# A change to a kernel

A Trainium2 kernel in Tile for eight cores. Each change is traced through the code before it is run; then its result is given, and at the end why.

## The inputs

From the reference program:

~~~python
D_MODEL = 1024
BATCH = 1
SEQ = 1024
DEPTH = 1
N_MIXERS = 2
EPS = 1e-6
GDN_QK_HEADS = 8
GDN_V_HEADS = 16
GDN_HEAD_DIM = 128
GDN_CONV = 4
GDN_CHUNK = 64
GDN_QK_W = GDN_QK_HEADS * GDN_HEAD_DIM
GDN_V_W = GDN_V_HEADS * GDN_HEAD_DIM
GDN_CONV_W = 2 * GDN_QK_W + GDN_V_W
GDN_IN = GDN_CONV_W + GDN_V_W + 2 * GDN_V_HEADS
NSA_HEADS = 16
NSA_GROUPS = 4
NSA_HPG = NSA_HEADS // NSA_GROUPS
NSA_HEAD_DIM = 64
NSA_CMP_LEN = 32
NSA_CMP_STRIDE = 16
NSA_SLC_LEN = 64
NSA_TOP_K = 8
NSA_WINDOW = 512
NSA_QBLOCK = 128
NSA_Q_W = NSA_HEADS * NSA_HEAD_DIM
NSA_KV_W = NSA_GROUPS * NSA_HEAD_DIM
NSA_IN = 2 * NSA_Q_W + 6 * NSA_KV_W + 3 * NSA_HEADS
REL_BUCKETS = 32
REL_MAX_DIST = 128
NEG_INF = -1e30
kernel_name = 'hybrid_gdn_nsa_adaln'
_drawn_inputs = setup_float32
def setup_float32(seed: int = 0) -> dict:
    key = jax.random.key(0)
    ks = jax.random.split(key, 20)
    n_a = (DEPTH + N_MIXERS - 1) // N_MIXERS
    n_b = DEPTH // N_MIXERS
    nrm = lambda k, shape, scale: jax.random.normal(k, shape, jnp.float32) * scale
    dt = jnp.exp(jax.random.uniform(ks[7], (n_a, GDN_V_HEADS), jnp.float32, math.log(1e-3), math.log(1e-1)))
    return {
        'x': nrm(ks[0], (BATCH, SEQ, D_MODEL), 1.0),
        'c': nrm(ks[1], (BATCH, D_MODEL), 1.0),
        'ada_w': nrm(ks[2], (DEPTH, D_MODEL, 3 * D_MODEL), D_MODEL ** -0.5),
        'ada_b': nrm(ks[3], (DEPTH, 3 * D_MODEL), 0.01),
        'norm_g': 1.0 + nrm(ks[4], (DEPTH, D_MODEL), 0.05),
        'gdn_w_in': nrm(ks[5], (n_a, D_MODEL, GDN_IN), D_MODEL ** -0.5),
        'gdn_conv_w': nrm(ks[6], (n_a, GDN_CONV, GDN_CONV_W), GDN_CONV ** -0.5),
        'gdn_a_log': jnp.log(jax.random.uniform(ks[8], (n_a, GDN_V_HEADS), jnp.float32, 1.0, 16.0)),
        'gdn_dt_bias': dt + jnp.log(-jnp.expm1(-dt)),
        'gdn_norm_w': 1.0 + nrm(ks[9], (n_a, GDN_HEAD_DIM), 0.05),
        'gdn_w_out': nrm(ks[10], (n_a, GDN_V_W, D_MODEL), GDN_V_W ** -0.5),
        'nsa_w_in': nrm(ks[11], (n_b, D_MODEL, NSA_IN), D_MODEL ** -0.5),
        'nsa_cmp_pos': nrm(ks[12], (n_b, 2, NSA_CMP_LEN, NSA_HEAD_DIM), 0.1),
        'nsa_cmp_w1': nrm(ks[13], (n_b, 2, NSA_CMP_LEN * NSA_HEAD_DIM, NSA_HEAD_DIM), (NSA_CMP_LEN * NSA_HEAD_DIM) ** -0.5),
        'nsa_cmp_w2': nrm(ks[14], (n_b, 2, NSA_HEAD_DIM, NSA_HEAD_DIM), NSA_HEAD_DIM ** -0.5),
        'nsa_w_out': nrm(ks[15], (n_b, NSA_Q_W, D_MODEL), NSA_Q_W ** -0.5),
        'rel_bias': nrm(ks[16], (REL_BUCKETS, NSA_HEADS), 0.5),
        'final_g': 1.0 + nrm(ks[17], (D_MODEL,), 0.05),
    }
def setup_float32(seed=0):
    import zlib
    import numpy as np
    out = dict(_drawn_inputs(seed))
    spreads = {}
    factors = {'ada_b': 5.087}
    for name, (base, spread) in spreads.items():
        noise = np.random.default_rng([zlib.crc32(name.encode()), seed]).standard_normal(out[name].shape)
        drawn = base * np.exp(spread * noise) if base else spread * noise
        out[name] = jnp.asarray(drawn.astype(out[name].dtype))
    for name, factor in factors.items():
        out[name] = (out[name] * factor).astype(out[name].dtype)
    return out
def setup_inputs():
    return {k: jnp.asarray(v).astype(jnp.bfloat16) for k, v in setup_float32(0).items()}
~~~

## The kernel

This version passes the check below.

~~~python
import concourse.bass as bass
import concourse.tile as tile
from concourse import mybir
from concourse.kernels.custom_comms.mesh import tile_mesh_allgather_device, tile_mesh_alltoall_device
BF = mybir.dt.bfloat16
F16 = mybir.dt.float16
F = mybir.dt.float32
ALU = mybir.AluOpType
AF = mybir.ActivationFunctionType
CORES = ("core_a", "core_b", "hbm")
GROUPS = [list(range(8))]
PIECES = [(0, 256), (256, 256), (512, 256), (768, 256)]
NQ = 4
EPS = 1e-6
def input_shard_spec():
    return {"ada_w": (None, None, CORES), "ada_b": (None, CORES)}
def kernel(tc, ins, outs):
    nc = tc.nc
    V, A, P, T = nc.vector, nc.scalar, nc.gpsimd, nc.tensor
    PE = []
    off = 0
    for s, n in PIECES:
        PE.append((s, n, n // 8, off))
        off += n // 8
    with (
        tc.sbuf_pool(name="const", bufs=1) as cp,
        tc.sbuf_pool(name="work", bufs=2) as wp,
        tc.psum_pool(name="ps", bufs=2) as pp,
        tc.psum_pool(name="ps1", bufs=1) as p1,
    ):
        def run(*gens):
            gens = list(gens)
            while gens:
                for g_ in list(gens):
                    if next(g_, 0) == 0:
                        gens.remove(g_)
        def chain(*gens):
            for g_ in gens:
                yield from g_
        def mmt(name="mm"):
            return pp.tile([128, 512], F, name=name, tag="mm")
        def gt(name="g"):
            return p1.tile([128, 512], F, name=name, tag="g")
        misc = p1.tile([128, 512], F, name="misc")
        def sct(w, n):
            if w == "B":
                return misc[:, 0:256]
            return p1.tile([128, n], F, name="sc" + w, tag="sc" + w)
        def ivx():
            return misc[:, 256:512]
        def tpt(name="tp"):
            return p1.tile([128, 1024], BF, name=name, tag="tp")
        def ivt(q):
            return p1.tile([128, 512], F, name="iv", tag=f"iv{q % 2}")
        x = ins["x"][0]
        st = cp.tile([19, 128], BF, name="st")
        st2 = cp.tile([25, 128], BF, name="st2")
        ada = cp.tile([128, 8, 384], BF, name="ada")
        nc.scalar.dma_start(out=ada[:], in_=ins["ada_w"][0].rearrange("(k p) c -> p k c", p=128))
        pid = nc.sync.partition_id()
        nc.scalar.dma_start(out=st[0:8, :], in_=ins["c"][0].rearrange("(k p) -> k p", p=128))
        nc.scalar.dma_start(out=st[16:19, :], in_=ins["ada_b"][0].rearrange("(k p) -> k p", p=128))
        nc.scalar.dma_start(out=st[8:16, :], in_=ins["norm_g"][0].rearrange("(k p) -> k p", p=128))
        xs = cp.tile([128, 1024], BF, name="xs")
        for (s, n, tk, o) in PE:
            nc.sync.dma_start(out=xs[o:o + tk, :], in_=x[bass.ds(pid * tk + s, tk), :])
        W = cp.tile([128, 8, 772], BF, name="W")
        win = ins["gdn_w_in"][0].rearrange("(k p) c -> p k c", p=128)
        cw = ins["gdn_conv_w"][0]
        nc.sync.dma_start(out=W[:, :, 128:256], in_=win[:, :, bass.ds(pid * 128 + 1024, 128)])
        nc.sync.dma_start(out=W[:, :, 0:128], in_=win[:, :, bass.ds(pid * 128, 128)])
        nc.sync.dma_start(out=st2[12:16, :], in_=cw[:, bass.ds(pid * 128 + 1024, 128)])
        nc.sync.dma_start(out=st2[8:12, :], in_=cw[:, bass.ds(pid * 128, 128)])
        nc.sync.dma_start(out=W[:, :, 256:512], in_=win[:, :, bass.ds(pid * 256 + 2048, 256)])
        nc.sync.dma_start(out=st2[16:20, :], in_=cw[:, bass.ds(pid * 256 + 2048, 128)])
        nc.sync.dma_start(out=st2[20:24, :], in_=cw[:, bass.ds(pid * 256 + 2176, 128)])
        nc.sync.dma_start(out=st2[24:25, :], in_=ins["gdn_norm_w"][:, :])
        nc.sync.dma_start(out=st2[0:8, :], in_=ins["final_g"][:].rearrange("(k p) -> k p", p=128))
        with nc.allow_non_contiguous_dma(reason="four columns"):
            nc.sync.dma_start(out=W[:, :, 768:770], in_=win[:, :, bass.ds(pid * 2 + 6144, 2)])
            nc.sync.dma_start(out=W[:, :, 770:772], in_=win[:, :, bass.ds(pid * 2 + 6160, 2)])
        al = cp.tile([128, 4], BF, name="al")
        nc.sync.dma_start(out=al[:, 0:2], in_=ins["gdn_a_log"][0:1, bass.ds(pid * 2, 2)].broadcast_to([128, 2]))
        nc.sync.dma_start(out=al[:, 2:4], in_=ins["gdn_dt_bias"][0:1, bass.ds(pid * 2, 2)].broadcast_to([128, 2]))
        nc.sync.dma_start(out=W[:, :, 512:768], in_=win[:, :, bass.ds(pid * 256 + 4096, 256)])
        WO = cp.tile([128, 16, 1024], BF, name="WO")
        wov = ins["gdn_w_out"][0].rearrange("(k p) c -> p k c", p=128)
        ident = cp.tile([128, 128], BF, name="ident")
        ones = cp.tile([128, 128], BF, name="ones")
        nones = cp.tile([128, 128], BF, name="nones")
        tri = cp.tile([128, 128], BF, name="tri")
        onesf = cp.tile([128, 128], F, name="onesf")
        trif = cp.tile([128, 128], F, name="trif")
        mQ = cp.tile([128, 4, 128], BF, name="mQ")
        mA = cp.tile([128, 4, 128], BF, name="mA")
        nhalf = cp.tile([128, 16], F, name="nhalf")
        V.memset(ones[:], 1.0)
        V.memset(nones[:], -1.0)
        V.memset(onesf[:], 1.0)
        V.memset(nhalf[:], -0.5)
        P.affine_select(out=ident[:], in_=ones[:], pattern=[[-1, 128]], base=0, channel_multiplier=1,
                        compare_op=ALU.is_equal, fill=0.0)
        P.affine_select(out=tri[:], in_=ones[:], pattern=[[1, 128]], base=0, channel_multiplier=-1,
                        compare_op=ALU.is_ge, fill=0.0)
        P.affine_select(out=trif[:], in_=onesf[:], pattern=[[1, 128]], base=0, channel_multiplier=-1,
                        compare_op=ALU.is_ge, fill=0.0)
        V.memset(mQ[:], 0.0)
        V.memset(mA[:], 0.0)
        P.affine_select(out=mQ[:], in_=mQ[:], pattern=[[0, 4], [1, 128]], base=0, channel_multiplier=-1,
                        compare_op=ALU.is_ge, fill=-1e30)
        P.affine_select(out=mA[:], in_=mA[:], pattern=[[0, 4], [-1, 128]], base=0, channel_multiplier=1,
                        compare_op=ALU.is_gt, fill=-1e30)
        id64 = cp.tile([128, 4, 64], F16, name="id64")
        masks = cp.tile([128, 3, 64], F16, name="masks")
        bms = []
        for w in (16, 32, 64):
            bm = wp.tile([128, 128 // w, w], BF, name=f"bm{w}", bufs=1)
            P.affine_select(out=bm[:], in_=ones[:].rearrange("p (a b) -> p a b", b=w), pattern=[[-w, 128 // w], [0, w]],
                            base=0, channel_multiplier=1, compare_op=ALU.is_ge, fill=0.0)
            P.affine_select(out=bm[:], in_=bm[:], pattern=[[w, 128 // w], [0, w]], base=w - 1,
                            channel_multiplier=-1, compare_op=ALU.is_ge, fill=0.0)
            bms.append(bm[:].rearrange("p a b -> p (a b)"))
        V.tensor_tensor(out=id64[:, 0, :], in0=ident[:, 0:64], in1=ident[:, 64:128], op=ALU.add)
        V.tensor_copy(id64[:, 1:4, :], id64[:, 0:1, :].broadcast_to([128, 3, 64]))
        for i in range(3):
            V.tensor_tensor(out=masks[:, i, :], in0=bms[i][:, 0:64], in1=bms[i][:, 64:128], op=ALU.add)
        for i in (2, 1):
            V.tensor_tensor(out=masks[:, i, :], in0=masks[:, i, :], in1=masks[:, i - 1, :], op=ALU.subtract)
        sel = cp.tile([128, 4], F, name="sel")
        V.tensor_tensor(out=sel[:], in0=ident[:, 28:32], in1=ident[:, 60:64], op=ALU.add)
        for j in (2, 3):
            V.tensor_tensor(out=sel[:], in0=sel[:], in1=ident[:, 32 * j + 28:32 * j + 32], op=ALU.add)
        tp = tpt()
        T.transpose(tp[:, 0:19], st[:], ident[0:19, 0:19])
        cs = cp.tile([128, 19], F, name="cs")
        V.tensor_copy(cs[:], tp[:, 0:19])
        ct = cp.tile([128, 8], F, name="ct")
        A.activation(ct[:], cs[:, 0:8], AF.Tanh, scale=0.5)
        cond = cp.tile([128, 8], BF, name="cond")
        V.scalar_tensor_tensor(out=cond[:], in0=ct[:], scalar=1.0, in1=cs[:, 0:8], op0=ALU.add, op1=ALU.mult)
        pm = mmt("pm")
        for j in range(3):
            for k in range(8):
                T.matmul(pm[:, j:j + 1], ada[:, k, j * 128:(j + 1) * 128], cond[:, k:k + 1],
                         start=(k == 0), stop=(k == 7))
        modl = cp.tile([128, 3], F, name="modl")
        V.scalar_tensor_tensor(out=modl[:], in0=pm[:, 0:3], scalar=0.5, in1=cs[:, 16:19], op0=ALU.mult, op1=ALU.add)
        mod8 = cp.tile([128, 8, 3], F, name="mod8")
        tile_mesh_allgather_device(tc, mod8[:], modl[:], "R p f -> S p R f", replica_groups=GROUPS)
        sqj = wp.tile([128, 1024], BF, name="sqj", bufs=1)
        xss = cp.tile([128, 1], F, name="xss")
        A.activation(sqj[:], xs[:], AF.Square, accum_out=xss[:])
        xms = cp.tile([128, 1], F, name="xms")
        V.tensor_scalar(out=xms[:], in0=xss[:], scalar1=1.0 / 1024, scalar2=EPS, op0=ALU.mult, op1=ALU.add)
        xr = cp.tile([128, 1], F, name="xr")
        P.tensor_tensor(out=xr[:], in0=xms[:], in1=nhalf[:, 0:1], op=ALU.pow)
        xn = wp.tile([128, 1024], BF, name="xn", tag="yo")
        V.tensor_scalar(out=xn[:], in0=xs[:], scalar1=xr[:], scalar2=None, op0=ALU.mult)
        modf = mod8[:].rearrange("p r j -> p (r j)")
        gs = cp.tile([128, 8], F, name="gs")
        V.scalar_tensor_tensor(out=gs[:], in0=modf[:, 8:16], scalar=1.0, in1=cs[:, 8:16], op0=ALU.add, op1=ALU.mult)
        xl = [cp.tile([128, 8, 32], BF, name=f"xl{q}") for q in range(NQ)]
        tp = tpt()
        for k in range(8):
            T.transpose(tp[:, k * 128:(k + 1) * 128], xn[:, k * 128:(k + 1) * 128], ident[:])
        pwm = mmt("pwm")
        for i in range(12):
            T.matmul(pwm[:], xn[:, 0:128], xn[:, 0:512], start=True, stop=True)
        tpq = tp[:].rearrange("p (k q t) -> p q k t", k=8, q=4)
        for q in range(NQ):
            xm = wp.tile([128, 8, 32], F, name="xm")
            V.tensor_tensor(out=xm[:], in0=tpq[:, q], in1=gs[:].unsqueeze(2).broadcast_to([128, 8, 32]), op=ALU.mult)
            V.tensor_tensor(out=xl[q][:], in0=xm[:], in1=modf[:, 0:8].unsqueeze(2).broadcast_to([128, 8, 32]), op=ALU.add)
        evall = cp.tile([128, NQ, 2048], BF, name="evall")
        ev = [evall[:, q, :].rearrange("p (r k t) -> p r k t", r=8, k=8) for q in range(NQ)]
        with tc.collective(replica_groups=GROUPS, shared_outs=[evall[:, q, :] for q in range(NQ)], sems=NQ) as cc:
            for q in range(NQ):
                cc.remote_dma_broadcast_einops(evall[:, q, :].rearrange("p (r f) -> p r f", r=8),
                                               xl[q][:].rearrange("p k t -> p (k t)"),
                                               remote_sem=cc.sems[q], repeat="R p f -> S p R f")
            for q in range(NQ):
                cc.wait_inc(cc.sems[q], 16, acquire=[evall[:, q, :]])
        for g in range(4):
            V.tensor_copy(WO[0:1, g * 4, 0:1], ev[NQ - 1][0:1, 0, 0, 0:1])
            nc.sync.dma_start(out=WO[:, g * 4:g * 4 + 4, :], in_=wov[:, g * 4:g * 4 + 4, :])
        tp = tpt()
        T.transpose(tp[:, 0:25], st2[:], ident[0:25, 0:25])
        cs2 = cp.tile([128, 25], F, name="cs2")
        V.tensor_copy(cs2[:], tp[:, 0:25])
        cd = cp.tile([128, 16, 128], BF, name="cd")
        for i in range(16):
            V.tensor_scalar(out=cd[:, i, :], in0=ident[:], scalar1=cs2[:, 8 + i:9 + i], scalar2=None, op0=ALU.mult)
        nw = cp.tile([128, 1], F, name="nw")
        V.tensor_scalar(out=nw[:], in0=cs2[:, 24:25], scalar1=0.5, scalar2=None, op0=ALU.mult)
        xT = cp.tile([128, 8, 128], BF, name="xT")
        tp = tpt()
        for k in range(8):
            T.transpose(tp[:, k * 128:(k + 1) * 128], xs[:, k * 128:(k + 1) * 128], ident[:])
        A.copy(xT[:].rearrange("p k i -> p (k i)"), tp[:])
        halo = [None]
        qkv = cp.tile([128, 4, 1024], BF, name="qkv")
        zs = cp.tile([128, 2, 1024], BF, name="zs")
        Ub, T64b = [], []
        for i in range(NQ):
            u = cp.tile([128, 4, 128], F16, name=f"U{i}")
            P.memset(u[:], 0.0)
            Ub.append(u)
            u = cp.tile([64, 4, 64], F16, name=f"T64{i}")
            P.memset(u[:], 0.0)
            T64b.append(u)
        S = []
        for h in range(2):
            s0 = wp.tile([128, 128], BF, name=f"S{h}", tag=f"S{h}")
            V.memset(s0[:], 0.0)
            S.append(s0)
        def proj(q):
            t0 = q * 256
            pre = wp.tile([128, 4, 259], BF, name="pre")
            if q == 0:
                V.memset(pre[:, :, 0:3], 0.0)
            else:
                V.tensor_copy(pre[:, :, 0:3], halo[0][:, :, 256:259])
            halo[0] = pre
            for tp2 in (0, 1, 2):
                ps = mmt("pj")
                for j in range(2):
                    t = tp2 * 2 + j
                    for k in range(8):
                        T.matmul(ps[:, j * 256:(j + 1) * 256], W[:, k, t * 128:(t + 1) * 128], ev[q][:, :, k, :],
                                 start=(k == 0), stop=(k == 7))
                if tp2 < 2:
                    o = pre[:, tp2 * 2:tp2 * 2 + 2, 3:259]
                    A.copy(o, ps[:].rearrange("p (t n) -> p t n", t=2))
                    pc = mmt("pc")
                    for j in range(2):
                        t = tp2 * 2 + j
                        for w in range(4):
                            T.matmul(pc[:, j * 256:(j + 1) * 256], cd[:, t * 4 + w, :],
                                     pre[:, t, w:w + 256], start=(w == 0), stop=(w == 3))
                    dst = qkv[:, tp2 * 2:tp2 * 2 + 2, t0:t0 + 256]
                else:
                    pc = ps
                    dst = zs[:, :, t0:t0 + 256]
                th = wp.tile([128, 512], BF, name="th")
                A.activation(th[:], pc[:], AF.Tanh, scale=0.5)
                V.scalar_tensor_tensor(out=dst, in0=th[:].rearrange("p (t n) -> p t n", t=2), scalar=1.0,
                                       in1=pc[:].rearrange("p (t n) -> p t n", t=2), op0=ALU.add, op1=ALU.mult)
                yield 1
        run(proj(0))
        run(proj(1))
        btq = []
        for q in range(NQ):
            pb = mmt("pb")
            for k in range(8):
                j = k % 4
                T.matmul(pb[32 * j:32 * j + 32, 0:256], W[:, k, 740:772], ev[q][:, :, k, :], start=(k < 4), stop=(k >= 4))
            bt = wp.tile([128, 256], F, name="bt", tag="xm")
            A.copy(bt[:], pb[:, 0:256])
            btq.append(bt)
            if q == 0:
                pba = gt("pba")
            for n in range(2):
                T.matmul(pba[:, (q * 2 + n) * 4:(q * 2 + n) * 4 + 4], bt[:, n * 128:n * 128 + 128], sel[:],
                         start=True, stop=True)
        ba = cp.tile([128, 8, 4], F, name="ba")
        V.tensor_copy(ba[:].rearrange("p n c -> p (n c)"), pba[:, 0:32])
        def sm(name, dt=F):
            return cp.tile([128, 8, 2], dt, name=name)
        def bc2(ap):
            return ap.unsqueeze(1).broadcast_to([128, 8, 2])
        beta, xa, ax, ex, lx, g = sm("beta"), sm("xa"), sm("ax"), sm("ex"), sm("lx"), sm("g")
        A.activation(beta[:], ba[:, :, 0:2], AF.Tanh, scale=0.5)
        V.tensor_scalar(out=beta[:], in0=beta[:], scalar1=0.5, scalar2=0.5, op0=ALU.mult, op1=ALU.add)
        ea = cp.tile([128, 2], F, name="ea")
        A.activation(ea[:], al[:, 0:2], AF.Exp)
        dtb = cp.tile([128, 2], F, name="dtb")
        V.tensor_copy(dtb[:], al[:, 2:4])
        V.tensor_tensor(out=xa[:], in0=ba[:, :, 2:4], in1=bc2(dtb[:]), op=ALU.add)
        A.activation(ax[:], xa[:], AF.Abs)
        A.activation(ex[:], ax[:], AF.Exp, scale=-1.0)
        A.activation(lx[:], ex[:], AF.Ln, bias=1.0)
        V.scalar_tensor_tensor(out=lx[:], in0=xa[:], scalar=0.0, in1=lx[:], op0=ALU.max, op1=ALU.add)
        V.scalar_tensor_tensor(out=g[:], in0=lx[:], scalar=-1.0, in1=bc2(ea[:]), op0=ALU.mult, op1=ALU.mult)
        gfl = g[:].rearrange("p n h -> p (n h)")
        pg = gt("pg")
        T.matmul(pg[:, 0:16], trif[:], gfl, start=True, stop=True)
        T.matmul(pg[:, 16:32], onesf[:], gfl, start=True, stop=True)
        gc = cp.tile([128, 16], F, name="gc")
        V.tensor_copy(gc[:], pg[:, 0:16])
        eg, ed, egt = sm("eg"), sm("ed"), sm("egt")
        fl = lambda t: t[:].rearrange("p n h -> p (n h)")
        A.activation(fl(eg), gc[:], AF.Exp)
        V.tensor_tensor(out=fl(ed), in0=pg[:, 16:32], in1=gc[:], op=ALU.subtract)
        A.activation(fl(ed), fl(ed), AF.Exp)
        A.activation(fl(egt), pg[:, 16:32], AF.Exp)
        R = [{} for _ in range(NQ)]
        def decays(q):
            us = slice(q * 2, q * 2 + 2)
            r = R[q]
            TG = wp.tile([128, 4, 128], F16, name="TG")
            P.tensor_tensor(out=TG[:], in0=tri[:].unsqueeze(1).broadcast_to([128, 4, 128]),
                            in1=g[:, us, :].rearrange("p n h -> p (n h)").unsqueeze(2).broadcast_to([128, 4, 128]),
                            op=ALU.mult)
            TGf = TG[:].rearrange("p u c -> p (u c)")
            pe = gt("pe")
            T.matmul(pe[:], ones[:], TGf, start=True, stop=True)
            egb = wp.tile([128, 512], BF, name="egb")
            A.activation(egb[:], pe[:], AF.Exp)
            yield 1
            pq = gt("pq")
            T.matmul(pq[:], ones[:], TGf, start=True, stop=False)
            for u in range(4):
                T.matmul(pq[:, u * 128:(u + 1) * 128], TG[:, u, :], nones[:], start=False, stop=False)
            T.matmul(pq[:], ident[:], mQ[:].rearrange("p u c -> p (u c)"), start=False, stop=True)
            DQ = wp.tile([128, 2, 2, 128], BF, name="DQ")
            A.activation(DQ[:].rearrange("p n h c -> p (n h c)"), pq[:], AF.Exp)
            yield 1
            pa = gt("pa")
            T.matmul(pa[:], nones[:], TGf, start=True, stop=False)
            for u in range(4):
                T.matmul(pa[:, u * 128:(u + 1) * 128], TG[:, u, :], ones[:], start=False, stop=False)
            T.matmul(pa[:], ident[:], mA[:].rearrange("p u c -> p (u c)"), start=False, stop=True)
            DA = wp.tile([128, 4, 128], BF, name="DA")
            A.activation(DA[:].rearrange("p u c -> p (u c)"), pa[:], AF.Exp)
            r["egb"], r["DQ"], r["DA"] = egb, DQ, DA
            yield 1
        def inv(q):
            t0 = q * 256
            r = R[q]
            egb, DQ, DA = r["egb"], r["DQ"], r["DA"]
            us = slice(q * 2, q * 2 + 2)
            ct_ = lambda name: cp.tile([128, 4, 128], BF, name=f"{name}{q}")
            sq = wp.tile([128, 2, 256], BF, name="sq")
            V.tensor_tensor(out=sq[:], in0=qkv[:, 0:2, t0:t0 + 256], in1=qkv[:, 0:2, t0:t0 + 256], op=ALU.mult)
            pG = gt("pG")
            for n in range(2):
                cs_ = slice(t0 + n * 128, t0 + (n + 1) * 128)
                T.matmul(pG[:, n * 256:(n + 1) * 256], qkv[:, 1, cs_], qkv[:, 0:2, cs_], start=True, stop=True)
            pGv = pG[:].rearrange("p (n t c) -> p n t c", n=2, t=2)
            pss = ivx()
            for t in (1, 0):
                for n in range(2):
                    T.matmul(pss[:, t * 2 + n:t * 2 + n + 1], sq[:, t, n * 128:(n + 1) * 128], ones[:, 0:1],
                             start=True, stop=True)
            ss = wp.tile([128, 4], F, name="ss")
            V.tensor_scalar(out=ss[:], in0=pss[:, 0:4], scalar1=4 * EPS, scalar2=None, op0=ALU.add)
            rk2 = wp.tile([128, 2], F, name="rk2")
            V.reciprocal(rk2[:], ss[:, 2:4])
            def bh(ap):
                return ap.unsqueeze(2).broadcast_to([128, 2, 2])
            aa = wp.tile([128, 2, 2], F, name="aa")
            V.tensor_tensor(out=aa[:], in0=beta[:, us, :], in1=bh(rk2[:]), op=ALU.mult)
            Am = wp.tile([128, 4, 128], F16, name="Am")
            for u in range(4):
                V.scalar_tensor_tensor(out=Am[:, u, :], in0=pGv[:, u // 2, 1, :], scalar=aa[:, u // 2, u % 2:u % 2 + 1],
                                       in1=DA[:, u, :], op0=ALU.mult, op1=ALU.mult)
            yield 1
            W64 = lambda name, n=1: wp.tile([128, n, 4, 64], F16, name=name, tag=f"{name}{q % 2}", bufs=1)
            HB = ((slice(0, 64), slice(0, 64)), (slice(64, 128), slice(64, 128)))
            AF_ = W64("AF")
            for rb, cb in HB:
                V.tensor_copy(AF_[rb, 0], Am[rb, :, cb])
            B = W64("B0", 3)
            mk = lambda i: masks[:, i, :].unsqueeze(1).broadcast_to([128, 4, 64])
            V.tensor_tensor(out=B[:, 0], in0=AF_[:, 0], in1=mk(0), op=ALU.mult)
            V.transpose(B[:, 2].rearrange("p u c -> p (u c)"), B[:, 0].rearrange("p u c -> p (u c)"))
            V.tensor_tensor(out=B[:, 1], in0=id64[:], in1=B[:, 0], op=ALU.subtract)
            Lo = W64("Lo", 2)
            c1 = cp.tile([128, 2], F, name=f"c1{q}")
            V.tensor_scalar(out=c1[:], in0=ss[:, 0:2], scalar1=EPS * 128, scalar2=None, op0=ALU.mult)
            rk = wp.tile([128, 2], F, name="rk")
            P.tensor_tensor(out=rk[:], in0=ss[:, 2:4], in1=nhalf[:, 0:2], op=ALU.pow)
            QKD = ct_("QKD")
            for n in range(2):
                V.tensor_tensor(out=QKD[:, n * 2:n * 2 + 2, :],
                                in0=pGv[:, n, 0, :].unsqueeze(1).broadcast_to([128, 2, 128]),
                                in1=DQ[:, n, :, :], op=ALU.mult)
            tp = tpt()
            for n in range(2):
                for t in range(3):
                    T.transpose(tp[:, (n * 3 + t) * 128:(n * 3 + t + 1) * 128],
                                qkv[:, 1 + t, t0 + n * 128:t0 + (n + 1) * 128], ident[:])
            KV = wp.tile([128, 2, 3, 128], BF, name="KV")
            A.copy(KV[:].rearrange("p n t c -> p (n t c)"), tp[:, 0:768])
            sV = wp.tile([128, 2, 2], F, name="sV")
            sW = wp.tile([128, 2, 2], F, name="sW")
            V.scalar_tensor_tensor(out=sW[:], in0=aa[:], scalar=-1.0, in1=eg[:, us, :], op0=ALU.mult, op1=ALU.mult)
            V.scalar_tensor_tensor(out=sV[:], in0=beta[:, us, :], scalar=0.5, in1=bh(rk[:]), op0=ALU.mult, op1=ALU.mult)
            yield 1
            Vb, Kd, QdT = ct_("Vb"), ct_("Kd"), ct_("QdT")
            Kw = wp.tile([128, 4, 128], BF, name="Kw")
            for n in range(2):
                for h in range(2):
                    u = n * 2 + h
                    V.tensor_scalar(out=Kw[:, u, :], in0=KV[:, n, 0, :], scalar1=sW[:, n, h:h + 1], scalar2=None, op0=ALU.mult)
                    V.tensor_scalar(out=Kd[:, u, :], in0=KV[:, n, 0, :], scalar1=ed[:, q * 2 + n, h:h + 1], scalar2=None,
                                    op0=ALU.mult)
                    V.tensor_scalar(out=Vb[:, u, :], in0=KV[:, n, 1 + h, :], scalar1=sV[:, n, h:h + 1], scalar2=None,
                                    op0=ALU.mult)
                V.tensor_tensor(out=QdT[:, n * 2:n * 2 + 2, :],
                                in0=qkv[:, 0, t0 + n * 128:t0 + (n + 1) * 128].unsqueeze(1).broadcast_to([128, 2, 128]),
                                in1=egb[:, n * 256:(n + 1) * 256].rearrange("p (h c) -> p h c", h=2), op=ALU.mult)
            r.update(QKD=QKD, QdT=QdT, Vb=Vb, Kd=Kd, c1=c1)
            for i in (0, 1):
                V.tensor_tensor(out=Lo[:, i], in0=AF_[:, 0], in1=mk(1 + i), op=ALU.mult)
            U, T64 = Ub[q], T64b[q]
            v4 = lambda ap: ap.rearrange("p (w u c) -> p w u c", u=4, c=64)
            def mm64(out, lhsT, rhs):
                for u in range(4):
                    for rb, _ in HB:
                        T.matmul(out[rb, u, :], lhsT[rb, u, :], rhs[rb, u, :], start=True, stop=True)
            yield 1
            p = v4(ivt(q)[:])
            mm64(p[:, 0], B[:, 2], B[:, 0])
            mm64(p[:, 1], B[:, 0], B[:, 2])
            B1 = W64("B1", 3)
            A.copy(B1[:, 0], p[:, 0])
            V.tensor_copy(B1[:, 2], p[:, 1])
            yield 1
            p = v4(ivt(q)[:])
            px = v4(ivx())
            mm64(px[:, 0], B1[:, 2], B[:, 1])
            mm64(p[:, 0], B1[:, 2], B1[:, 0])
            mm64(p[:, 1], B1[:, 0], B1[:, 2])
            B2 = W64("B2", 3)
            V.tensor_tensor(out=B2[:, 1], in0=px[:, 0], in1=B[:, 1], op=ALU.add)
            A.copy(B2[:, 0:3:2], p)
            yield 1
            p = v4(ivt(q)[:])
            mm64(p[:, 0], B2[:, 2], B2[:, 1])
            mm64(p[:, 1], B2[:, 0], B2[:, 2])
            B3 = W64("B3", 3)
            V.tensor_tensor(out=B3[:, 1], in0=p[:, 0], in1=B2[:, 1], op=ALU.add)
            A.copy(B3[:, 2], p[:, 1])
            yield 1
            p = v4(ivt(q)[:])
            mm64(p[:, 0], B3[:, 2], B3[:, 1])
            SU = W64("SU0", 2)
            V.tensor_tensor(out=SU[:, 0], in0=p[:, 0], in1=B3[:, 1], op=ALU.add)
            V.transpose(SU[:, 1].rearrange("p u c -> p (u c)"), SU[:, 0].rearrange("p u c -> p (u c)"))
            for i in (0, 1):
                yield 1
                p = v4(ivt(q)[:])
                mm64(p[:, 0], Lo[:, i], SU[:, 1])
                Z = W64("Z")
                V.tensor_tensor(out=Z[:, 0], in0=id64[:], in1=p[:, 0], op=ALU.subtract)
                yield 1
                p = v4(ivt(q)[:])
                if i == 0:
                    mm64(p[:, 0], Z[:, 0], SU[:, 0])
                    mm64(p[:, 1], SU[:, 0], Z[:, 0])
                    SU1 = W64("SU1", 2)
                    A.copy(SU1[:, 0], p[:, 0])
                    V.tensor_copy(SU1[:, 1], p[:, 1])
                    SU = SU1
                else:
                    mm64(p[:, 1], SU[:, 0], Z[:, 0])
                    for u in range(4):
                        T.matmul(p[0:64, 0, u, :], Z[0:64, 0, u, :], SU[0:64, 0, u, :], start=True, stop=True)
                    V.tensor_copy(U[64:128, :, 64:128], p[64:128, 1])
                    A.copy(U[0:64, :, 0:64], p[0:64, 1])
                    A.copy(T64[:], p[0:64, 0])
            yield 1
            p2 = ivt(q)
            p2v = p2[0:64, 0:256].rearrange("p (u c) -> p u c", u=4)
            for u in range(4):
                T.matmul(p2v[:, u, :], Am[64:128, u, 0:64], U[64:128, u, 64:128], start=True, stop=True)
            X2 = wp.tile([64, 4, 64], F16, name="X2")
            A.copy(X2[:], p2v)
            yield 1
            p3 = ivt(q)
            p3v = p3[0:64, 0:256].rearrange("p (u c) -> p u c", u=4)
            for u in range(4):
                T.matmul(p3v[:, u, :], T64[:, u, :], X2[:, u, :], start=True, stop=True)
            V.tensor_scalar(out=U[0:64, :, 64:128], in0=p3v, scalar1=-1.0, scalar2=None, op0=ALU.mult)
            r["U"] = U
            yield 1
            pw = gt("pw")
            for u in range(4):
                T.matmul(pw[:, u * 128:(u + 1) * 128], Kw[:, u, :], U[:, u, :], start=True, stop=True)
            wT = ct_("wT")
            A.copy(wT[:].rearrange("p u c -> p (u c)"), pw[:])
            r["wT"] = wT
            yield 1
        def scan(q):
            r, og = R[q], ogs[q]
            for n in range(2):
                ch = q * 2 + n
                pvs = sct("A", 512)
                pv, psn = pvs[:, 0:256], pvs[:, 256:512]
                for h in range(2):
                    u = n * 2 + h
                    T.matmul(pv[:, h * 128:(h + 1) * 128], r["U"][:, u, :], r["Vb"][:, u, :], start=True, stop=False)
                    T.matmul(pv[:, h * 128:(h + 1) * 128], r["wT"][:, u, :], S[h][:], start=False, stop=True)
                vn = wp.tile([128, 2, 128], BF, name="vn")
                A.copy(vn[:].rearrange("p h c -> p (h c)"), pv)
                po = sct("B", 256)
                pov = po.rearrange("p (h c) -> p h c", h=2)
                for h in range(2):
                    u = n * 2 + h
                    T.matmul(pov[:, h, :], r["QdT"][:, u, :], S[h][:], start=True, stop=False)
                    T.matmul(pov[:, h, :], r["QKD"][:, u, :], vn[:, h, :], start=False, stop=True)
                if ch < 7:
                    for h in range(2):
                        T.matmul(psn[:, h * 128:(h + 1) * 128], r["Kd"][:, n * 2 + h, :], vn[:, h, :],
                                 start=True, stop=True)
                        sn = wp.tile([128, 128], BF, name=f"S{h}", tag=f"S{h}")
                        V.scalar_tensor_tensor(out=sn[:], in0=S[h][:], scalar=egt[:, ch, h:h + 1],
                                               in1=psn[:, h * 128:(h + 1) * 128], op0=ALU.mult, op1=ALU.add)
                        S[h] = sn
                yield 1
                oss = wp.tile([128, 2], F, name="oss")
                jk = wp.tile([128, 128], BF, name="jk")
                for h in range(2):
                    A.activation(jk[:], pov[:, h, :], AF.Square, accum_out=oss[:, h:h + 1])
                orr = wp.tile([128, 2], F, name="orr")
                V.tensor_scalar(out=orr[:], in0=oss[:], scalar1=1.0 / 128, scalar2=r["c1"][:, n:n + 1], op0=ALU.mult,
                                op1=ALU.add)
                P.tensor_tensor(out=orr[:], in0=orr[:], in1=nhalf[:, 0:2], op=ALU.pow)
                yield 1
                ogt = wp.tile([128, 2, 128], BF, name="ogt")
                for h in range(2):
                    A.activation(ogt[:, h, :], pov[:, h, :], AF.Copy, scale=orr[:, h:h + 1])
                tp = tpt()
                for h in range(2):
                    T.transpose(tp[:, h * 128:(h + 1) * 128], ogt[:, h, :], ident[:])
                for h in range(2):
                    V.scalar_tensor_tensor(out=og[:, n * 4:n * 4 + 4, h, :],
                                           in0=tp[:, h * 128:(h + 1) * 128].rearrange("p (d t) -> p d t", d=4), scalar=nw[:],
                                           in1=zs[:, h, ch * 128:ch * 128 + 128].rearrange("p (d t) -> p d t", d=4),
                                           op0=ALU.mult, op1=ALU.mult)
                yield 1
        oas = {}
        def exchange(pi):
            og = ogs[pi]
            s, ln, tk, o = PE[pi]
            oa = cp.tile([128, 8, 2, tk], BF, name=f"oa{pi}")
            tile_mesh_alltoall_device(tc, oa[:].rearrange("p r h t -> p r (h t)"), og[:].rearrange("p r h t -> p r (h t)"),
                                      replica_groups=GROUPS, stream="tokens")
            oas[pi] = oa
        def out_piece(pi):
            s, ln, tk, o = PE[pi]
            oa = oas[pi]
            py = mmt("py")
            pyv = py[:, 0:8 * tk].rearrange("p (m t) -> p m t", m=8)
            for m in range(8):
                for k in range(16):
                    T.matmul(pyv[:, m, :], WO[:, k, m * 128:(m + 1) * 128], oa[:, k // 2, k % 2, :],
                             start=(k == 0), stop=(k == 15))
            yield 1
            x1 = wp.tile([128, 8, tk], F, name="x1")
            V.tensor_tensor(out=x1[:], in0=pyv, in1=modf[:, 16:24].unsqueeze(2).broadcast_to([128, 8, tk]), op=ALU.mult)
            V.tensor_tensor(out=x1[:], in0=x1[:], in1=xT[:, :, o:o + tk], op=ALU.add)
            sq = wp.tile([128, 8, tk], BF, name="sqx")
            A.activation(sq[:], x1[:], AF.Square)
            ps = mmt("pso")
            for m in range(8):
                T.matmul(ps[0:tk, 0:1], sq[:, m, :], ones[:, 0:1], start=(m == 0), stop=(m == 7))
            rr = wp.tile([tk, 1], F, name="rr")
            V.tensor_scalar(out=rr[:], in0=ps[0:tk, 0:1], scalar1=1.0 / 1024, scalar2=EPS, op0=ALU.mult, op1=ALU.add)
            P.tensor_tensor(out=rr[:], in0=rr[:], in1=nhalf[0:tk, 0:1], op=ALU.pow)
            xo = wp.tile([128, 8, tk], BF, name="xo")
            V.tensor_tensor(out=xo[:], in0=x1[:], in1=cs2[:, 0:8].unsqueeze(2).broadcast_to([128, 8, tk]), op=ALU.mult)
            yield 1
            tp = tpt()
            for m in range(8):
                T.transpose(tp[0:tk, m * 128:(m + 1) * 128], xo[:, m, :], ident[:])
            yo = wp.tile([tk, 1024], BF, name="yo", tag="yo")
            A.activation(yo[:, 0:512], tp[0:tk, 0:512], AF.Copy, scale=rr[:])
            V.tensor_scalar(out=yo[:, 512:1024], in0=tp[0:tk, 512:1024], scalar1=rr[:], scalar2=None, op0=ALU.mult)
            ya = evall[0:tk].rearrange("p q f -> p (q f)").rearrange("p (r f) -> p r f", r=8)
            tile_mesh_allgather_device(tc, ya, yo[:], "R p f -> S p R f", replica_groups=GROUPS, stream="rows")
            nc.sync.dma_start(out=outs[0][0, s:s + ln, :].rearrange("(r t) c -> t r c", r=8), in_=ya)
        ogs = [cp.tile([128, 8, 2, tk], BF, name=f"og{i}") for i, (s, ln, tk, o) in enumerate(PE)]
        run(decays(0), decays(1))
        run(inv(0), inv(1))
        run(proj(2))
        run(proj(3), decays(2), decays(3))
        run(scan(0), inv(2), inv(3))
        exchange(0)
        run(scan(1))
        exchange(1)
        run(out_piece(0))
        run(scan(2))
        exchange(2)
        run(out_piece(1))
        run(scan(3))
        exchange(3)
        run(out_piece(2))
        run(out_piece(3))
~~~

## The check

Each version is built for the chip and then run in the instruction-level simulator with its race detector on. The run must end, and the outputs must be finite and agree with the reference within bounds. A version can fail by a data race, a semaphore race, a deadlock, NaN or inf, wrong values, a read of memory that it has not written, or a refusal by the build. The simulator fills memory that was never written with NaN and refuses most reads of bytes that still belong to an earlier tile. Tile gives a tile its slot at its first write; tiles of one tag take their slots in the order in which the code first writes them, while other ready work may be reordered; a deadlock over slots is found when the kernel is built.

## Change 1, to the kernel above

~~~diff
--- before.py
+++ after.py
@@ -221,46 +221,49 @@
             else:
                 V.tensor_copy(pre[:, :, 0:3], halo[0][:, :, 256:259])
             halo[0] = pre
-            for tp2 in (0, 1, 2):
+            def mm_w(tp2):
                 ps = mmt("pj")
                 for j in range(2):
                     t = tp2 * 2 + j
                     for k in range(8):
                         T.matmul(ps[:, j * 256:(j + 1) * 256], W[:, k, t * 128:(t + 1) * 128], ev[q][:, :, k, :],
                                  start=(k == 0), stop=(k == 7))
-                if tp2 < 2:
-                    o = pre[:, tp2 * 2:tp2 * 2 + 2, 3:259]
-                    A.copy(o, ps[:].rearrange("p (t n) -> p t n", t=2))
-                    pc = mmt("pc")
-                    for j in range(2):
-                        t = tp2 * 2 + j
-                        for w in range(4):
-                            T.matmul(pc[:, j * 256:(j + 1) * 256], cd[:, t * 4 + w, :],
-                                     pre[:, t, w:w + 256], start=(w == 0), stop=(w == 3))
-                    dst = qkv[:, tp2 * 2:tp2 * 2 + 2, t0:t0 + 256]
-                else:
-                    pc = ps
-                    dst = zs[:, :, t0:t0 + 256]
+                return ps
+            def silu(ps, dst):
                 th = wp.tile([128, 512], BF, name="th")
-                A.activation(th[:], pc[:], AF.Tanh, scale=0.5)
+                A.activation(th[:], ps[:], AF.Tanh, scale=0.5)
                 V.scalar_tensor_tensor(out=dst, in0=th[:].rearrange("p (t n) -> p t n", t=2), scalar=1.0,
-                                       in1=pc[:].rearrange("p (t n) -> p t n", t=2), op0=ALU.add, op1=ALU.mult)
-                yield 1
+                                       in1=ps[:].rearrange("p (t n) -> p t n", t=2), op0=ALU.add, op1=ALU.mult)
+            def conv(tp2):
+                pc = mmt("pc")
+                for j in range(2):
+                    t = tp2 * 2 + j
+                    for w in range(4):
+                        T.matmul(pc[:, j * 256:(j + 1) * 256], cd[:, t * 4 + w, :], pre[:, t, w:w + 256],
+                                 start=(w == 0), stop=(w == 3))
+                silu(pc, qkv[:, tp2 * 2:tp2 * 2 + 2, t0:t0 + 256])
+            for tp2 in range(2):
+                ps = mm_w(tp2)
+                A.copy(pre[:, tp2 * 2:tp2 * 2 + 2, 3:259], ps[:].rearrange("p (t n) -> p t n", t=2))
+                yield 1
+            for tp2 in range(2):
+                conv(tp2)
+                yield 1
+            silu(mm_w(2), zs[:, :, t0:t0 + 256])
+            yield 1
         run(proj(0))
-        run(proj(1))
-        btq = []
-        for q in range(NQ):
-            pb = mmt("pb")
-            for k in range(8):
-                j = k % 4
-                T.matmul(pb[32 * j:32 * j + 32, 0:256], W[:, k, 740:772], ev[q][:, :, k, :], start=(k < 4), stop=(k >= 4))
-            bt = wp.tile([128, 256], F, name="bt", tag="xm")
-            A.copy(bt[:], pb[:, 0:256])
-            btq.append(bt)
-            if q == 0:
-                pba = gt("pba")
-            for n in range(2):
-                T.matmul(pba[:, (q * 2 + n) * 4:(q * 2 + n) * 4 + 4], bt[:, n * 128:n * 128 + 128], sel[:],
+        pba = gt("pba")
+        for h in range(2):
+            pb = ivt(h)
+            for q in (2 * h, 2 * h + 1):
+                for k in range(8):
+                    j = k % 4
+                    T.matmul(pb[32 * j:32 * j + 32, (q % 2) * 256:(q % 2) * 256 + 256], W[:, k, 740:772], ev[q][:, :, k, :],
+                             start=(k < 4), stop=(k >= 4))
+            bt = wp.tile([128, 512], F, name="bt", bufs=1)
+            A.copy(bt[:], pb[:])
+            for n in range(4):
+                T.matmul(pba[:, (h * 4 + n) * 4:(h * 4 + n) * 4 + 4], bt[:, n * 128:n * 128 + 128], sel[:],
                          start=True, stop=True)
         ba = cp.tile([128, 8, 4], F, name="ba")
         V.tensor_copy(ba[:].rearrange("p n c -> p (n c)"), pba[:, 0:32])
@@ -276,8 +279,8 @@
         dtb = cp.tile([128, 2], F, name="dtb")
         V.tensor_copy(dtb[:], al[:, 2:4])
         V.tensor_tensor(out=xa[:], in0=ba[:, :, 2:4], in1=bc2(dtb[:]), op=ALU.add)
-        A.activation(ax[:], xa[:], AF.Abs)
-        A.activation(ex[:], ax[:], AF.Exp, scale=-1.0)
+        V.scalar_tensor_tensor(out=ax[:], in0=xa[:], scalar=-1.0, in1=xa[:], op0=ALU.mult, op1=ALU.min)
+        A.activation(ex[:], ax[:], AF.Exp)
         A.activation(lx[:], ex[:], AF.Ln, bias=1.0)
         V.scalar_tensor_tensor(out=lx[:], in0=xa[:], scalar=0.0, in1=lx[:], op0=ALU.max, op1=ALU.add)
         V.scalar_tensor_tensor(out=g[:], in0=lx[:], scalar=-1.0, in1=bc2(ea[:]), op0=ALU.mult, op1=ALU.mult)
@@ -304,24 +307,24 @@
             TGf = TG[:].rearrange("p u c -> p (u c)")
             pe = gt("pe")
             T.matmul(pe[:], ones[:], TGf, start=True, stop=True)
-            egb = wp.tile([128, 512], BF, name="egb")
-            A.activation(egb[:], pe[:], AF.Exp)
+            st_ = (lambda i: ada[:].rearrange("p k c -> p (k c)")[:, ((q - 2) * 3 + i) * 512:((q - 2) * 3 + i + 1) * 512]) if q >= 2 else (
+                lambda i: cp.tile([128, 512], BF, name=f"dec{q}{i}")[:])
+            egb, DQ, DA = st_(0), st_(1), st_(2)
+            A.activation(egb, pe[:], AF.Exp)
             yield 1
             pq = gt("pq")
             T.matmul(pq[:], ones[:], TGf, start=True, stop=False)
             for u in range(4):
                 T.matmul(pq[:, u * 128:(u + 1) * 128], TG[:, u, :], nones[:], start=False, stop=False)
             T.matmul(pq[:], ident[:], mQ[:].rearrange("p u c -> p (u c)"), start=False, stop=True)
-            DQ = wp.tile([128, 2, 2, 128], BF, name="DQ")
-            A.activation(DQ[:].rearrange("p n h c -> p (n h c)"), pq[:], AF.Exp)
+            A.activation(DQ, pq[:], AF.Exp)
             yield 1
             pa = gt("pa")
             T.matmul(pa[:], nones[:], TGf, start=True, stop=False)
             for u in range(4):
                 T.matmul(pa[:, u * 128:(u + 1) * 128], TG[:, u, :], ones[:], start=False, stop=False)
             T.matmul(pa[:], ident[:], mA[:].rearrange("p u c -> p (u c)"), start=False, stop=True)
-            DA = wp.tile([128, 4, 128], BF, name="DA")
-            A.activation(DA[:].rearrange("p u c -> p (u c)"), pa[:], AF.Exp)
+            A.activation(DA, pa[:], AF.Exp)
             r["egb"], r["DQ"], r["DA"] = egb, DQ, DA
             yield 1
         def inv(q):
@@ -353,7 +356,7 @@
             Am = wp.tile([128, 4, 128], F16, name="Am")
             for u in range(4):
                 V.scalar_tensor_tensor(out=Am[:, u, :], in0=pGv[:, u // 2, 1, :], scalar=aa[:, u // 2, u % 2:u % 2 + 1],
-                                       in1=DA[:, u, :], op0=ALU.mult, op1=ALU.mult)
+                                       in1=DA[:, u * 128:u * 128 + 128], op0=ALU.mult, op1=ALU.mult)
             yield 1
             W64 = lambda name, n=1: wp.tile([128, n, 4, 64], F16, name=name, tag=f"{name}{q % 2}", bufs=1)
             HB = ((slice(0, 64), slice(0, 64)), (slice(64, 128), slice(64, 128)))
@@ -374,7 +377,7 @@
             for n in range(2):
                 V.tensor_tensor(out=QKD[:, n * 2:n * 2 + 2, :],
                                 in0=pGv[:, n, 0, :].unsqueeze(1).broadcast_to([128, 2, 128]),
-                                in1=DQ[:, n, :, :], op=ALU.mult)
+                                in1=DQ[:, n * 256:n * 256 + 256].rearrange("p (h c) -> p h c", h=2), op=ALU.mult)
             tp = tpt()
             for n in range(2):
                 for t in range(3):
@@ -393,10 +396,9 @@
                 for h in range(2):
                     u = n * 2 + h
                     V.tensor_scalar(out=Kw[:, u, :], in0=KV[:, n, 0, :], scalar1=sW[:, n, h:h + 1], scalar2=None, op0=ALU.mult)
-                    V.tensor_scalar(out=Kd[:, u, :], in0=KV[:, n, 0, :], scalar1=ed[:, q * 2 + n, h:h + 1], scalar2=None,
+                    P.tensor_scalar(out=Kd[:, u, :], in0=KV[:, n, 0, :], scalar1=ed[:, q * 2 + n, h:h + 1], scalar2=None,
                                     op0=ALU.mult)
-                    V.tensor_scalar(out=Vb[:, u, :], in0=KV[:, n, 1 + h, :], scalar1=sV[:, n, h:h + 1], scalar2=None,
-                                    op0=ALU.mult)
+                    A.activation(Vb[:, u, :], KV[:, n, 1 + h, :], AF.Copy, scale=sV[:, n, h:h + 1])
                 V.tensor_tensor(out=QdT[:, n * 2:n * 2 + 2, :],
                                 in0=qkv[:, 0, t0 + n * 128:t0 + (n + 1) * 128].unsqueeze(1).broadcast_to([128, 2, 128]),
                                 in1=egb[:, n * 256:(n + 1) * 256].rearrange("p (h c) -> p h c", h=2), op=ALU.mult)
@@ -475,7 +477,7 @@
             V.tensor_scalar(out=U[0:64, :, 64:128], in0=p3v, scalar1=-1.0, scalar2=None, op0=ALU.mult)
             r["U"] = U
             yield 1
-            pw = gt("pw")
+            pw = ivt(q)
             for u in range(4):
                 T.matmul(pw[:, u * 128:(u + 1) * 128], Kw[:, u, :], U[:, u, :], start=True, stop=True)
             wT = ct_("wT")
@@ -572,19 +574,21 @@
             tile_mesh_allgather_device(tc, ya, yo[:], "R p f -> S p R f", replica_groups=GROUPS, stream="rows")
             nc.sync.dma_start(out=outs[0][0, s:s + ln, :].rearrange("(r t) c -> t r c", r=8), in_=ya)
         ogs = [cp.tile([128, 8, 2, tk], BF, name=f"og{i}") for i, (s, ln, tk, o) in enumerate(PE)]
-        run(decays(0), decays(1))
+        run(decays(0))
+        run(proj(1))
+        run(decays(1), decays(2), decays(3))
         run(inv(0), inv(1))
         run(proj(2))
-        run(proj(3), decays(2), decays(3))
+        run(proj(3))
         run(scan(0), inv(2), inv(3))
         exchange(0)
         run(scan(1))
         exchange(1)
-        run(out_piece(0))
         run(scan(2))
         exchange(2)
-        run(out_piece(1))
+        run(out_piece(0))
         run(scan(3))
         exchange(3)
+        run(out_piece(1))
         run(out_piece(2))
         run(out_piece(3))
~~~

### Trace

**Step 1. The hunks in order.**
1. `proj` is split into `mm_w`, `silu` and `conv`. It touches PSUM tag `mm` (2 slots), SBUF tags `pre` and `th`, and buffers `qkv` and `zs`.
2. The gate projection `pb` moves from `mm` to `iv0`/`iv1`, two quarters per bank. `bt` becomes [128,512] F with its own tag and one buffer. `pba` is created first, in tag `g`. `run(proj(1))` leaves this place.
3. `ax` becomes a VectorE product and minimum, and `Exp` loses `scale=-1.0`.
4. `decays` results move from `wp` tags `egb`, `DQ`, `DA` to `dec{q}{i}` tiles (q<2) or to slices of `ada` (q≥2).
5. `inv` indexes the flat `DA` and `DQ`.
6. `Kd` moves to GpSimd and `Vb` to ScalarE.
7. `pw` moves from `g` to `iv`.
8. The schedule: `run(decays(0))`, `run(proj(1))`, `run(decays(1), decays(2), decays(3))`; `proj(3)` alone; `out_piece` calls moved later.

**Step 2. `proj`.** Does `conv` read columns of `pre` that nobody wrote? Columns 0:3 come from the memset or the halo copy. The two `A.copy(pre[:, tp2 * 2:tp2 * 2 + 2, 3:259], ...)` write rows 0:2 and 2:4, both before `conv(0)`. For t=0, w=3 the read is 3:259, the last column written. In `mm`, the order is pj0, pj1, pc0, pc1, pj2. With two slots, pc0 needs pj0 released, and its only reader is the copy already issued. pc1 likewise follows pj1. pj2 follows pc0, whose readers are the Tanh and the VectorE product. No slot waits on later work. `halo[0]` for q=1 is q=0's full `pre`, since each `proj` runs alone. This part holds.

**Step 3. The gate projection.** For h=0, `pb` is in iv0. For q=0, k=0..3 start quadrants 0, 32, 64, 96 on columns 0:256, and k=4..7 add there. For q=1, the starts clear the bank's bits per quadrant, but q=0's groups are already finished and clearing touches bits only, as the Trainium skill's PSUM page says. Columns 256:512 then accumulate properly. For h=1 the same happens in iv1. The weight slice 740:772 is 32 columns, matching 32 output partitions. `bt` columns n·128 for n=0..3 land at `pba` offset (4h+n)·4: 0, 4, 8, 12, then 16..28, which is chunk order. With one `bt` buffer, h=1's copy waits on h=0's four `sel` matmuls, issued earlier. All bytes of `pb` are written before the full-width copy. `pba[:, 0:32]` is fully written.

**Step 4. `ax`.** (xa·−1) min xa equals −|xa|, so `Exp` gives exp(−|xa|), as before.

**Step 5. `ada` as storage.** The flat width is 8·384 = 3072. For q=2 the slices are 0:1536, and for q=3 1536:3072, in three 512s each. The last reader of the weights is the `pm` matmul, traced earlier and tracked on the same tile. dtype is BF in both uses. The `dec` tiles for q=0,1 take six times 1 KiB, the amount freed by three tags of two buffers. `bt` adds 2 KiB, so the space growth is small.

**Step 6. `inv`.** Index u·128 in `DA` and n·256 with (h c) in `DQ` match u = 2n+h. `Kd` on GpSimd reads `KV` and `ed` and writes SBUF only, so no PSUM operand appears. `Vb` uses a per-partition F scale on a Copy, with SBUF operands. `pw` in iv{q%2} follows `p3`, whose reader has been issued.

**Step 7. Three `decays` at once.** Does every per-generator tile have a slot when three generators are interleaved? The line kept from the passing code is `TG = wp.tile([128, 4, 128], F16, name="TG")`, in `wp` with `bufs=2`. The change does not enlarge it. `run` takes one step of each generator per round.

decays(0) alone: TG0 takes one slot; its `pe`, `pq` and `pa` are all issued, so it is released.

Round 1 of the three:
- decays(1): TG1 written by `P.tensor_tensor(out=TG[:], ...)`, taking slot one. `pe1` in tag `g` is written and drained by the Exp.
- decays(2): TG2 takes the second slot, reusing TG0's or the free one. `pe2` follows `pe1` in `g`.
- decays(3): TG3 needs a slot, while TG1 and TG2 hold both.

When can TG1 be released? It is read again in round 2 by `T.matmul(pq[:], ones[:], TGf, ...)` and `TG[:, u, :]`, and in round 3 by the `pa` matmuls. TG2 has the same later readers. So neither can be released before its own `pa`.

**Step 8. Can `pq1` and `pa1` be reached before TG3?** They sit in PSUM tag `g`, from `gt` with one slot. The code's first writes in `g` are pe1, pe2, pe3, pq1, pq2, pq3, pa1, and so on. Tiles of one tag are first written in the code's order, so pq1 cannot take the slot ahead of pe3. pe3's matmul reads TG3. TG3 waits for TG1 or TG2 to be released. That needs pa1 or pa2, which come after pe3 in `g`. The cycle is TG3 → release of TG1 → pa1 → pe3 → TG3. The freedom to reorder other ready work does not break it, since the blocked tiles are of the ordered tags themselves. The earlier schedule never ran more than two `decays` together, which is exactly two `TG` slots.

**Step 9. The remaining schedule.** `run(scan(0), inv(2), inv(3))` keeps at most two `inv` alive, so `Am` and `Kw` with two buffers fit. The later `out_piece` calls still come after their own `exchange`; `oas[pi]` exists each time. `evall` is overwritten by `ya` only after all `proj`, as the first `out_piece` comes still later. Nothing here is met before Step 8.

**Step 10. Weighing.** The numeric edits, the new `ada` storage and the moved PSUM tiles all close. The slot cycle between tag `TG` (two slots, three live tiles) and tag `g` (one slot) is independent of timing and of values. The forecast is a deadlock over slots, found when the kernel is built.

Verdict before the run: it deadlocks (chance of passing: 4 in 100).

### Result

The version deadlocked.

~~~text
concourse.bass_interp.DeadlockException: Deadlock detected!
Tile TG_635 (needed by I-636, InstTensorTensor from kernel.py::304) is waiting for a slot of tag 'TG' (without tag= or offset=, a tile's tag is its name) of pool 'work' (bufs=2); all of that tag's slots are held by TG_622, TG_630.
If the tiles on a line above must be live at the same time, raise bufs= for their tag or give some of them another tag.
Core 0, ins I-638, InstMatmult from kernel.py::309 deadlocked waiting for instruction I-636, InstTensorTensor from kernel.py::304 to complete in instruction I-638
Core 0, ins I-639, InstActivation from kernel.py::313 deadlocked waiting for instruction I-638, InstMatmult from kernel.py::309 to complete in instruction I-639
Core 0, ins I-641, InstMatmult from kernel.py::316 deadlocked waiting for instruction I-638, InstMatmult from kernel.py::309 to start in instruction I-641
Core 0, ins I-642, InstMatmult from kernel.py::318 deadlocked waiting for instruction I-638, InstMatmult from kernel.py::309 to start in instruction I-642
Core 0, ins I-642, InstMatmult from kernel.py::318 deadlocked waiting for instruction I-641, InstMatmult from kernel.py::316 to start in instruction I-642
Core 0, ins I-643, InstMatmult from kernel.py::318 deadlocked waiting for instruction I-638, InstMatmult from kernel.py::309 to start in instruction I-643
Core 0, ins I-643, InstMatmult from kernel.py::318 deadlocked waiting for instruction I-641, InstMatmult from kernel.py::316 to start in instruction I-643
Core 0, ins I-643, InstMatmult from kernel.py::318 deadlocked waiting for instruction I-642, InstMatmult from kernel.py::318 to start in instruction I-643
Core 0, ins I-644, InstMatmult from kernel.py::318 deadlocked waiting for instruction I-643, InstMatmult from concourse/kern
~~~

## Trying a fix

Steps 7 and 8 found this fault. TG_622 and TG_630 are TG1 and TG2, holding both slots; TG_635 is TG3, and I-638 at line 309 is pe3's matmul, which heads the `g` order. The log's last line is cut. A third TG slot breaks the cycle.

~~~diff
--- before.py
+++ after.py
@@ -301,5 +301,5 @@
             us = slice(q * 2, q * 2 + 2)
             r = R[q]
-            TG = wp.tile([128, 4, 128], F16, name="TG")
+            TG = wp.tile([128, 4, 128], F16, name="TG", bufs=3)
             P.tensor_tensor(out=TG[:], in0=tri[:].unsqueeze(1).broadcast_to([128, 4, 128]),
                             in1=g[:, us, :].rearrange("p n h -> p (n h)").unsqueeze(2).broadcast_to([128, 4, 128]),
~~~

Three slots hold TG1, TG2 and TG3 until their `pa` matmuls, so pe3 can be written and drained, and pq1 follows in `g`. The extra slot takes 1 KiB per partition; a count of the printed tiles gives about 193 KiB of roughly 208 KiB. The results in `dec` and `ada` have separate places. What remains is a hidden fault in the later `out_piece` order or in the engine moves of `Kd` and `Vb`, which looks unlikely. Chance of passing: 88 in 100.

The patched version passed the check.

The pass confirms that a third `TG` slot closes the cycle and that the build has room for it; the patched version was not run on a chip. The patch cures the fault for the check, adds no order, and keeps all of the change for 1 KiB per partition. `run(decays(1), decays(2))` before `run(decays(3))` should also do. The engine moves of `Kd` and `Vb` and the `out_piece` order were not tested alone.

## Why change 1 failed

Tiles of one tag that are live together need that many slots; the rule comes from the check's slot order and from the message's advice on `bufs=`. Before the change the schedule protected the same `TG` line: `run(decays(0), decays(1))` and later `run(proj(3), decays(2), decays(3))` kept at most two in use.

On a chip. The build stops while the instructions are being ordered, so no program exists and nothing reaches a chip.

The trace in hindsight. The forecast of the trace was right, and by the cause that the message reports. Steps 7 and 8 decided it. The shown part of the message prints the order of the matmuls and does not name tag `g`.

The recounts agree: 3072 columns of `ada`, six `dec` tiles of 1 KiB against 6 KiB freed, 2 KiB for `bt`, and offsets 0 to 28 in `pba`, four columns each.

The failing run settles only the slot cycle, since the build stopped there. The edits closed in Steps 2 to 6 and 9 stand unchanged in the patched version, whose pass supports them together under the check. No second fault showed.

To carry over. When a schedule change interleaves more generators, count for each rotating tag the tiles written before the first holder's last reader, and compare that with `bufs`. Then see whether that reader stands, in the first-write order of another tag, behind work that needs the extra tile.
